# A change to a kernel

A Trainium2 kernel in Tile. Each change is traced through the code before it is run; then its result is given, and at the end why.

## The inputs

From the reference program:

~~~python
D_MODEL = 1024
BATCH = 1
SEQ = 1024
DEPTH = 2
DEC_BATCH = 8
DEC_SEQ = 4
PAST_LEN = 8192
PAGE_SIZE = 128
HEAD_DIM = 64
N_HEADS = D_MODEL // HEAD_DIM
N_GLA = (5 * N_HEADS) // 16
N_RET = (5 * N_HEADS) // 16
N_RWKV = N_HEADS - N_GLA - N_RET
MIX_WIDTH = N_HEADS * HEAD_DIM
RWKV_W = N_RWKV * HEAD_DIM
GLA_DK = HEAD_DIM // 2
GLA_K = N_GLA * GLA_DK
GLA_V = N_GLA * HEAD_DIM
RET_W = N_RET * HEAD_DIM
LORA_W = max(32, int(round(1.8 * D_MODEL ** 0.5 / 32)) * 32)
LORA_A = max(32, int(round(1.8 * D_MODEL ** 0.5 / 32)) * 32)
LORA_G = max(32, int(round(0.6 * D_MODEL ** 0.8 / 32)) * 32)
GLA_LORA = 16
GLA_GATE_NORM = 16.0
CHUNK = 64
D_FF = ((8 * D_MODEL // 3 + 127) // 128) * 128
CONV_W = 3
ALPHA = (2 * DEPTH) ** 0.25
BETA = (8 * DEPTH) ** -0.25
RWKV_GN_EPS = 64e-5
LN_EPS = 1e-5
RMS_EPS = 1e-6
ROPE_BASE = 10000.0
RWKV_SIZES = (RWKV_W, RWKV_W, RWKV_W, LORA_W, LORA_A, LORA_G)
RWKV_COLS = sum(RWKV_SIZES)
GLA_COLS = sum(GLA_SIZES)
~~~

The reference program's inputs, by name, type and shape:

~~~text
x_prompt: float32 [1, 1024, 1024]
x_sample: float32 [8, 4, 1024]
state_rwkv: float32 [2, 8, 6, 64, 64]
state_shift: float32 [2, 8, 1440]
state_gla: float32 [2, 8, 5, 32, 64]
state_ret: float32 [2, 8, 5, 64, 64]
state_conv: float32 [2, 8, 2, 5632]
w_in: float32 [2, 1024, 3696]
rwkv_mu: float32 [2, 1440]
rwkv_w0: float32 [2, 384]
rwkv_bw: float32 [2, 64, 384]
rwkv_a0: float32 [2, 384]
rwkv_ba: float32 [2, 64, 384]
rwkv_bg: float32 [2, 160, 384]
rwkv_kk: float32 [2, 384]
rwkv_ka: float32 [2, 384]
rwkv_rk: float32 [2, 6, 64]
rwkv_lnw: float32 [2, 384]
rwkv_lnb: float32 [2, 384]
gla_bgk: float32 [2, 16, 160]
gla_bgk_b: float32 [2, 160]
gla_norm_w: float32 [2, 64]
w_out: float32 [2, 1024, 1024]
ln1_g: float32 [2, 1024]
ln1_b: float32 [2, 1024]
ln2_g: float32 [2, 1024]
ln2_b: float32 [2, 1024]
ffn_up: float32 [2, 1024, 5632]
ffn_conv_w: float32 [2, 3, 5632]
ffn_conv_b: float32 [2, 5632]
ffn_down: float32 [2, 2816, 1024]
~~~

## The kernel

This version passes the check below. Parts that the changes do not touch are left out, as marked.

~~~python
import math
from contextlib import ExitStack
import numpy as np
import concourse.bass as bass
import concourse.tile as tile
from concourse import mybir
from concourse._compat import with_exitstack
F32 = mybir.dt.float32
F32R = mybir.dt.float32r
I32 = mybir.dt.int32
AF = mybir.ActivationFunctionType
ALU = mybir.AluOpType
PSUM = bass.MemoryType.PSUM
DRAM = bass.MemoryType.DRAM
P = 128
DEPTH = 2
D = 1024
KD = D // P
SEQ = 1024
NSEQ = 8
NSTEP = 4
NS = NSEQ * NSTEP
T = SEQ + NS
PAST = 8192
D_FF = 2816
NJ = D_FF // P
ALPHA = (2 * DEPTH) ** 0.25
NPAIR = 3
NA = 3 + 3 * NPAIR
GW = 320
HOP, STATE, SOLVE = 1.4, 2.5, 30
MID = 0.9
FB, BB = 2, 3
WBUFS = 5
EXPM05 = math.exp(-0.5)
NB = ((0, 384), (384, 384), (768, 288))
TT = [(t // 3, (t % 3) * P, P) for t in range(6)] + [(2, NS, P), (2, NS + P, P), (2, 0, NS)]
TS = 8
PP_MU, PP_W0, PP_A0, PP_KK, PP_KA, PP_RK = 0, 12, 15, 18, 21, 24
PP_LN = 27
PP_CV = 59
NPP = PP_CV + 4 * 2 * NJ
PB_LNW, PB_LNB, PB_GNW, PB_BGK = 0, 384, 768, 832
NPB = 992
CS = {}
# ... lines 46 to 52 left out
NCS = _off
class Event:
    def set(self, after=0.0):
        self.time = Event.clock() + after
    time = None
class Stream:
    def __init__(self, gen):
        self.gen, self.ready, self.event = gen, 0.0, None
    def at(self):
        if self.event is not None and self.event.time is not None:
            self.ready, self.event = self.event.time, None
        return None if self.event is not None else self.ready
    def step(self, clock):
        x = next(self.gen, self)
        if x is self:
            return False
        if isinstance(x, Event):
            self.event = x
        else:
            self.ready = clock() + x
        return True
class Tensor:
    def __init__(self, tc, engine):
        self.tc, self.engine, self.t, self.last = tc, engine, 0.0, None
        Event.clock = self.clock
    def clock(self):
        return self.t
    def order(self, ins, cols, passes):
        ins = ins.ins
        if self.last is not None:
            self.tc.add_manual_dep(ins, self.last.name, mybir.DependencyInfo(mybir.DependencyClass.NoSync, mybir.DependencyReason.DATA),
                                   reason="order of the tensor engine")
        self.last = ins
        self.t += max(0.025, cols * passes / 2400)
    def matmul(self, out, lhsT, rhs, start, stop):
        cols = int(np.prod(rhs.shape[1:]))
        self.order(self.engine.matmul(out, lhsT, rhs, start=start, stop=stop), cols, 4 if rhs.dtype == F32 else 1)
    def transpose(self, out, in_, identity):
        self.order(self.engine.transpose(out, in_, identity), identity.shape[1], 4)
    def run(self, streams, filler):
        streams = list(streams)
        while streams:
            ready = [s for s in streams + filler if s.at() is not None and s.ready <= self.t + 0.02]
            if not ready:
                self.t = min(s.ready for s in streams + filler if s.at() is not None)
                continue
            s = ready[0]
            if not s.step(self.clock):
                (streams if s in streams else filler).remove(s)
@with_exitstack
def step_kernel(ctx: ExitStack, tc: tile.TileContext, xT, wA, wB, wO, wU, wD, pp, pb, lora, bg, bgk, shT, cvT, srw, sgl, srt,
                cst, rot, yT, o_rwp, o_shp, o_glp, o_rtp, o_cvp, o_rws, o_gls, o_rts, depth=DEPTH):
    nc = tc.nc
    V, A, G, TE = nc.vector, nc.scalar, nc.gpsimd, Tensor(tc, nc.tensor)
    run = TE.run
    def pool(name, bufs=1, space=None, stack=ctx):
        kw = {} if space is None else {"space": space}
        return stack.enter_context(tc.tile_pool(name=name, bufs=bufs, reuse_waits="tile", **kw))
    cp = pool("cp")
    xp = pool("xp")
    wp = pool("wp")
    dp = pool("dp", 1, DRAM)
    pg = pool("pg", 3, PSUM)
    cs = cp.tile([P, NCS], F32, name="cs")
    nc.sync.dma_start(cs, cst)
    def C(name, rows=P, r0=0):
        o, w = CS[name]
        return cs[r0:r0 + rows, o:o + w]
    ident = C("id")
    def eps(i, rows=P):
        o = CS["eps"][0] + i
        return cs[:rows, o:o + 1]
    def split(dst_h, dst_l, src, le=None):
        A.copy(dst_h, src)
        (le or G).tensor_tensor(dst_l, src, dst_h.bitcast(F32), ALU.subtract)
    def weight(ap, k, c, per, name, pl=None, bufs=WBUFS):
        out = []
        for a in range(0, k, per):
            n = per * c
            raw = wp.tile([P, 640], F32, tag="wr", name=f"{name}r{a}", bufs=2)[:, :n]
            lo = (pl or wp).tile([P, 512 if pl else 640], F32R, tag="wl", name=f"{name}l{a}", bufs=bufs)[:, :n]
            h = (pl or wp).tile([P, 512 if pl else 640], F32R, tag="wh", name=f"{name}h{a}", bufs=bufs)[:, :n]
            nc.sync.dma_start(raw.rearrange("p (a b) -> p a b", a=per), ap[:, a:a + per])
            split(h, lo, raw)
            out += [(h[:, i * c:(i + 1) * c], lo[:, i * c:(i + 1) * c]) for i in range(per)]
        return out
    def rsqrt(pl, x, mul, add):
        r, n = x.shape
        v, y, t = (pl.tile([P, 12], F32, tag=f"nw{i}", name=f"nw{i}", bufs=2)[:r, :n] for i in range(3))
        V.tensor_scalar(v, x, mul, add, ALU.mult, ALU.add)
        V.tensor_scalar(t.bitcast(I32), v.bitcast(I32), 1, None, ALU.logical_shift_right)
        V.tensor_scalar(y.bitcast(I32), t.bitcast(I32), -1.0, float(0x5f3759df), ALU.mult, ALU.add)
        for _ in range(3):
            V.tensor_tensor(t, y, y, ALU.mult)
            V.scalar_tensor_tensor(t, t, -0.5, v, ALU.mult, ALU.mult)
            V.scalar_tensor_tensor(y, t, 1.5, y, ALU.add, ALU.mult)
        return y
    def mm3(ps, lh, ll, rh, rl, first, last):
        TE.matmul(ps, lh, rh, start=first, stop=False)
        TE.matmul(ps, lh, rl, start=False, stop=False)
        TE.matmul(ps, ll, rh, start=False, stop=last)
    def xtiles(what, n):
        w = NB[n][1]
        return (xp.tile([P, KD, w], F32R, tag=f"xh{n}", name=f"{what}h{n}"), xp.tile([P, KD, w], F32R, tag=f"xl{n}", name=f"{what}l{n}"))
    def gemm_ch(w, xs, n, name):
        ps = pg.tile([P, 512], F32, tag="g", name=name)[:, :NB[n][1]]
        xh, xl = xs[n]
        for k in range(KD):
            mm3(ps, w[k][0], w[k][1], xh[:, k], xl[:, k], k == 0, k == KD - 1)
        return ps
    rkvd = dp.tile([P, 4, NPAIR, T], F32, name="rkvd")
    shd = dp.tile([3, P, T], F32, name="shd")
    tokd = dp.tile([9, P, 7 * GW + 160], F32, name="tokd")
    ydram = dp.tile([9, P, 704], F32, name="ydram")
    xdram = dp.tile([KD, P, T], F32, name="xdram")
    xs = []
    with tc.tile_pool(name="x0", bufs=6, reuse_waits="tile") as x0:
        for n, (o, w) in enumerate(NB):
            hl = xtiles("x", n)
            for k in range(KD):
                raw = x0.tile([P, 384], F32, tag="t", name="x0t")[:, :w]
                nc.scalar.dma_start(raw, xT[k, :, o:o + w])
                split(hl[0][:, k], hl[1][:, k], raw, V if k % 2 else G)
            xs.append(hl)
    for l in range(depth):
        last = l == depth - 1
        lstk = ExitStack()
        lp = lstk.enter_context(tc.tile_pool(name=f"lp{l}", bufs=1, reuse_waits="tile"))
        ppt = lp.tile([P, NPP], F32, tag="ppt", name="ppt")
        nc.scalar.dma_start(ppt, pp[l])
        def pc(i, rows=P, r0=0):
            return ppt[r0:r0 + rows, i:i + 1]
        pbt = lp.tile([P, NPB], F32, name="pbt")
        nc.scalar.dma_start(pbt, pb[l].partition_broadcast(P))
        lneps = lp.tile([P, 1], F32, tag="lneps", name="lneps")
        G.memset(lneps, 1e-5)
        rstk = ExitStack()
        rp = rstk.enter_context(tc.tile_pool(name=f"rp{l}", bufs=1, reuse_waits="tile"))
        pz = rstk.enter_context(tc.tile_pool(name=f"pz{l}", bufs=1, space=PSUM, reuse_waits="tile"))
        pm = rstk.enter_context(tc.tile_pool(name=f"pm{l}", bufs=2, space=PSUM, reuse_waits="tile"))
        lorat = rp.tile([P, 384], F32, name="lorat")
        nc.scalar.dma_start(lorat, lora[l])
        bgt = rp.tile([P, 2, 384], F32, name="bgt")
        nc.scalar.dma_start(bgt[:, 0], bg[l, 0:P])
        nc.scalar.dma_start(bgt[:32, 1], bg[l, P:P + 32])
        bgkt = rp.tile([48, 160], F32, name="bgkt")
        nc.scalar.dma_start(bgkt[32:48], bgk[l])
        sht = rp.tile([P, NA, 8], F32, name="sht")
        nc.scalar.dma_start(sht, shT[l])
        nsh = rp.tile([P, NA, 9], F32, name="nsh")
        plast = rp.tile([P, NA], F32, name="plast")
        dv = rp.tile([P, 24], F32, name="dv")
# ... lines 205 to 208 left out
        rkc = rp.tile([P, NPAIR, 2], F32, name="rkc")
        for j in range(NPAIR):
            V.tensor_scalar(rkc[:, j], C("h2"), pc(PP_RK + j), None, ALU.mult)
        sts = [rp.tile([P, NPAIR, P], F32, tag=f"st{i}", name=f"st{i}") for i in range(2)]
        for t in sts:
            G.memset(t, 0.0)
        def dvc(i, rows=P, r0=0):
            return dv[r0:r0 + rows, i:i + 1]
        def shifted(ps, n, m, dst, rows=P):
            W = NB[n][1]
            t = rp.tile([P, 384], F32, tag="mixt", name="mixt", bufs=1)[:rows, :W]
            mu = pc(PP_MU + m, rows)
            o = 0
            if n == 2:
                o = NS
                p3 = ps[:, 0:NS].rearrange("p (b t) -> p b t", b=8)
                t3 = t[:, 0:NS].rearrange("p (b t) -> p b t", b=8)
                A.activation(t3[:, :, 1:4], p3[:rows, :, 0:3], AF.Copy, scale=mu)
                G.tensor_scalar(t3[:, :, 0], sht[:rows, m], mu, None, ALU.mult)
                V.tensor_copy(nsh[:, m, 1:9], p3[:, :, 3])
                V.tensor_copy(nsh[:, m, 0:1], ps[:, W - 1:W])
            A.activation(t[:, o + 1:W], ps[:rows, o:W - 1], AF.Copy, scale=mu)
            if n == 0:
                G.memset(t[:, 0:1], 0.0)
            else:
                G.tensor_scalar(t[:, o:o + 1], plast[:rows, m:m + 1], mu, None, ALU.mult)
            if n < 2:
                A.copy(plast[:, m:m + 1], ps[:, W - 1:W])
            V.scalar_tensor_tensor(dst, ps[:rows], dvc(m, rows), t, ALU.mult, ALU.add)
        def log_gates(part, gk):
            z = rp.tile([P, T], F32, tag="rn", name="z")[:, :960].rearrange("p (i c) -> p i c", i=6)
            tts = [t for t in range(9) if TT[t][0] in part]
            for i, tt in enumerate(tts):
                n, o, rows = TT[tt]
                c = NB[n][0] + o
                if i % 3 == 0:
                    zp = pg.tile([P, 512], F32, tag="g", name="zp")
                zt = zp[:rows, i % 3 * 160:(i % 3 + 1) * 160]
                TE.matmul(zt, gk[32:48, c:c + rows], bgkt[32:48], start=True, stop=True)
                V.tensor_tensor(z[:rows, i], zt, pbt[:rows, PB_BGK:PB_BGK + 160], ALU.add)
            e = rp.tile([P, 1024], F32, tag="S", name="e")[:, :960].rearrange("p (i c) -> p i c", i=6)
            a = len(tts)
            rg = ((P, 0, a),) if tts[-1] < TS else ((P, 0, a - 1), (NS, a - 1, a))
            for r, a, b in rg:
                A.activation(e[:r, a:b], z[:r, a:b], AF.Abs)
                A.activation(e[:r, a:b], e[:r, a:b], AF.Exp, scale=-1.0)
            for r, a, b in rg:
                A.activation(e[:r, a:b], e[:r, a:b], AF.Ln, bias=eps(3, r))
                V.scalar_tensor_tensor(z[:r, a:b], z[:r, a:b], 0.0, e[:r, a:b], ALU.min, ALU.subtract)
                nc.sync.dma_start(tokd[tts[a]:tts[b - 1] + 1, :r, 960:1120].rearrange("i p c -> p i c"), z[:r, a:b])
        def removal_key(j, k):
            rn = rp.tile([P, T], F32, tag="rn", name="rn")
            for o, W in NB:
                x = rn[:, o:o + W]
                A.activation(x, k[:, o:o + W], AF.Square, scale=pc(PP_KK + j))
                ss = pg.tile([P, 512], F32, tag="g", name="ss")[:, :W]
                TE.matmul(ss, C("bones"), x, start=True, stop=True)
                V.tensor_scalar(x, ss, 1e-24, None, ALU.max)
            A.activation(rn, rn, AF.Ln, scale=65536.0)
            A.activation(rn, rn, AF.Exp, scale=-0.5, bias=eps(4))
            V.scalar_tensor_tensor(rn, k, pc(PP_KK + j), rn, ALU.mult, ALU.mult)
            nc.sync.dma_start(rkvd[:, 2, j], rn)
        PLACE = (0, 1, 3)
        later = None
        w = weight(wA[l, 0], KD, P, 4, "wA0")
        for m in range(NA):
            j, i = divmod(m - 3, 3)
            whole = rp.tile([P, T], F32, tag="kn", name="kn") if m == 2 or m > 3 and i == 1 else None
            wn = weight(wA[l, m + 1], KD, P, 4, f"wA{m + 1}") if m + 1 < NA else weight(wB[l, 0], KD, GW, 2, "wB0")
            for n, (o, W) in enumerate(NB):
                ps = gemm_ch(w, xs, n, f"pa{m}_{n}")
                t = rp.tile([P, 384], F32, tag="mx", name="mx", bufs=2)[:, :W] if whole is None or m == 2 else whole[:, o:o + W]
                if m < 3:
                    rows = P if m < 2 else 32
                    shifted(ps, n, m, t[:rows], rows)
                    if m == 0:
                        A.activation(t[0:64], t[0:64], AF.Tanh)
                    else:
                        A.activation(t[:rows], t[:rows], AF.Tanh, scale=0.5)
                        V.tensor_scalar(t[:rows], t[:rows], 0.5, 0.5, ALU.mult, ALU.add)
                    nc.sync.dma_start(shd[m, :rows, o:o + W], t[:rows])
                    if m == 2:
                        A.copy(whole[32:48, o:o + W], ps[32:48])
                else:
                    shifted(ps, n, m, t)
                    nc.sync.dma_start(rkvd[:, PLACE[i], j, o:o + W], t)
                if n == 0 and later:
                    later()
                    later = None
            w = wn
            if m == 2:
                later = lambda k=whole: (log_gates((0, 1), k), log_gates((2,), k))
            elif whole is not None:
                later = lambda j=j, k=whole: removal_key(j, k)
        nc.sync.dma_start(o_shp[l], nsh)
        def pmt(name):
            return pm.tile([P, 512], F32, tag="m", name=name)
        def pq(name):
            return pz.tile([P, 512], F32, tag="q", name=name)
        class Batch:
            pass
        def rwkv_front(s):
            s.W, s.g, s.t = (NS, 8, 4) if s.smp else (P, 2, 64)
            b, W = s.b, s.W
            cols = slice(768, 768 + NS) if s.smp else slice(b * P + (NS if b >= 6 else 0), (b + 1) * P + (NS if b >= 6 else 0))
            def tmp(tag, w=P, bufs=1, name=None):
                return rp.tile([P, NPAIR, w], F32, tag=tag, name=name or tag, bufs=bufs)
            s.sh = [rp.tile([P, 2, P], F32, tag="sh", name="sh", bufs=3)[:, :, :W], rp.tile([32, P], F32, tag="sg", name="sg", bufs=3)[:, :W]]
            nc.sync.dma_start(s.sh[0], shd[0:2, :, cols].rearrange("i p t -> p i t"))
            nc.sync.dma_start(s.sh[1], shd[2, :32, cols])
            x = rp.tile([P, 3, NPAIR, P], F32, tag="x", name="x", bufs=1)[:, :, :, :W]
            nc.sync.dma_start(x.rearrange("p i j t -> p (i j) t"), rkvd[:, 0:3].rearrange("p i j t -> p (i j) t")[:, :, cols])
            r, k, kkn = (x[:, i] for i in range(3))
            s.v = tmp("v", bufs=2)[:, :, :W]
            nc.sync.dma_start(s.v, rkvd[:, 3, :, cols])
            s.ra, s.bk = tmp("ra", 256, 3), tmp("bk", 256)
            s.p = rp.tile([P, 390], F32, tag="pt", name="pt", bufs=3)[:, 0:NPAIR * s.g * (s.t + 1)].rearrange("p (j c t) -> p j c t", j=NPAIR, c=s.g)
            s.bn = rp.tile([P, 6], F32, tag="bn", name="bn", bufs=2)[:W]
            def pair(x):
                if s.smp:
                    y = x[:, :, 0:2 * W].rearrange("p j (i c t) -> p j i c t", i=2, c=8)
                    return [y[:, :, i] for i in range(2)], lambda j: x[:, j, 0:2 * W]
                y = x.rearrange("p j (c i t) -> p j c i t", i=2, c=2)
                return [y[:, :, :, i] for i in range(2)], lambda j, c: x[:, j, c * P:(c + 1) * P]
            def ct(x):
                return x.rearrange("p j (c t) -> p j c t", c=s.g)
            (ra, s.raj), (bk, s.bkj) = pair(s.ra), pair(s.bk)
            yield 3.0
            zw, za = (pmt(n)[:, 0:NPAIR * W].rearrange("p (j t) -> p j t", j=NPAIR) for n in ("zw", "za"))
            for i, z in enumerate((zw, za)):
                for j in range(NPAIR):
                    hs = slice(i * 64, i * 64 + 64)
                    TE.matmul(z[:, j], lorat[hs, j * P:(j + 1) * P], s.sh[0][hs, 0], start=True, stop=True)
            L, ta, pi = tmp("L")[:, :, :W], tmp("ta")[:, :, :W], tmp("pi")[:, :, :W]
            for j in range(NPAIR):
                A.activation(L[:, j], zw[:, j], AF.Tanh, bias=dvc(12 + j), scale=0.5)
            for j in range(NPAIR):
                A.activation(ta[:, j], za[:, j], AF.Tanh, bias=dvc(15 + j), scale=0.5)
            V.tensor_scalar(L, L, -0.5 * EXPM05, -0.5 * EXPM05, ALU.mult, ALU.add)
            mask = C("scan")[:, 0:NS] if s.smp else C("scan")[:, NS:NS + P]
            for j in range(NPAIR):
                V.tensor_tensor_scan(L[:, j], mask, L[:, j], 0.0, ALU.mult, ALU.add)
            A.activation(pi, L, AF.Exp, scale=-1.0)
            G.memset(s.p[:, :, :, 0:1], 1.0)
            A.activation(s.p[:, :, :, 1:], ct(L), AF.Exp)
            kf = tmp("L", name="kf")[:, :, :W]
            for j in range(NPAIR):
                A.activation(kf[:, j], ta[:, j], AF.Identity, scale=dvc(18 + j), bias=dvc(21 + j))
            G.tensor_tensor(k, kf, k, ALU.mult)
            s.rk = tmp("rk")[:, :, :W]
            G.tensor_tensor(s.rk, r, k, ALU.mult)
            V.scalar_tensor_tensor(ta, ta, 1.0, kkn, ALU.add, ALU.mult)
            for js in [slice(j, j + 1) for j in range(NPAIR)] if s.smp else [slice(0, NPAIR)]:
                V.scalar_tensor_tensor(ra[1][:, js], ct(kkn)[:, js], -1.0, s.p[:, js, :, 0:s.t], ALU.mult, ALU.mult)
                V.scalar_tensor_tensor(bk[0][:, js], ct(ta)[:, js], 0.5, ct(pi)[:, js], ALU.mult, ALU.mult)
                V.tensor_tensor(bk[1][:, js], ct(k)[:, js], ct(pi)[:, js], ALU.mult)
                G.tensor_tensor(ra[0][:, js], ct(r)[:, js], s.p[:, js, :, 1:], ALU.mult)
            yield 8.0
        def rwkv_mid(s):
            W = s.W
            ra, bk = s.raj, s.bkj
            s.gm = rp.tile([P, NPAIR, 512], F32, tag="gm", name="gm", bufs=2)
# ... lines 371 to 391 left out
            s.bkt = rp.tile([P, NPAIR, 256], F32, tag="bkt", name="bkt", bufs=2)
            s.sav = rp.tile([P, 2, 384], F32, tag="sav", name="sav", bufs=2)
            s.vt = rp.tile([P, 384], F32, tag="vt", name="vt", bufs=2)[:W]
# ... lines 395 to 424 left out
        def rwkv_solve(s):
            ns = 6 if s.smp else 24
            gd = dp.tile([24, 1024], F32, tag="gd", name="gd", bufs=2)[:ns]
            ud = dp.tile([24, 1024], F32, tag="ud", name="ud", bufs=2)[:ns]
            def pieces(x):
                x = x.rearrange("q (s t) -> s q t", t=32)
                if s.smp:
                    for j in range(NPAIR):
                        yield s.gm[0:NS, j, 0:P].rearrange("p (h i t) -> p h i t", h=2, i=2)[:, :, 1], x[:, 2 * j:2 * j + 2]
                    return
                g3 = s.gm.rearrange("p j (c t) -> p (j c) t", t=P)
                for d in range(2):
                    yield g3[d * 32:(d + 1) * 32, :, 64 + d * 32:96 + d * 32], x[:, d * 12:d * 12 + 12]
            for g, x in pieces(gd):
                nc.sync.dma_start(x, g)
            N = rp.tile([P, 1024], F32, tag="S", name="N")[:4 * ns]
            nc.sync.dma_start(N, gd.unsqueeze(1).to_broadcast([ns, 4, 1024]))
            N = N.rearrange("p (s t) -> p s t", t=32)
            U = rp.tile([P, 8, 32], F32, tag="U", name="U")[:4 * ns]
            G.tensor_copy(U.rearrange("p s t -> p (s t)"), C("unit", 4 * ns))
            for i in range(31):
                nr = i // 4 + 1
                tm = rp.tile([P, 256], F32, tag="tm", name="tm")[:4 * ns, :nr * (31 - i)].rearrange("p (a b) -> p a b", a=nr)
# ... lines 448 to 454 left out
        def rwkv_merge(s):
# ... lines 456 to 459 left out
            x11 = rp.tile([P, 384], F32, tag="x11", name="x11")
# ... lines 461 to 477 left out
        def rwkv_gate(s):
            gp = pq("gp")
            TE.matmul(gp[:s.W, 0:384], s.sh[0][:, 1], bgt[:, 0], start=True, stop=False)
            TE.matmul(gp[:s.W, 0:384], s.sh[1], bgt[0:32, 1], start=False, stop=True)
            s.gc = rp.tile([P, 384], F32, tag="gc", name="gc")[:s.W]
            A.copy(s.gc, gp[:s.W, 0:384])
        def rwkv_core(Cn, gmc, savc, state, update, ysd):
            C2, w = 2 * Cn, len(gmc) * P
            zy = pz.tile([P, 512], F32, tag="zy", name="zy")
# ... lines 487 to 490 left out
            zs = rp.tile([64, 384], F32, tag="zs", name="zs")[:Cn, :w]
            A.copy(zs, zy[Cn:C2, :w])
            yield HOP
            sp = pz.tile([P, 512], F32, tag="su", name="sp")
# ... lines 495 to 502 left out
        def prompt_chunk(s, c, st, new, ysd):
# ... lines 504 to 506 left out
            def state(zy):
                for j in range(NPAIR):
                    TE.matmul(zy[:, j * P:(j + 1) * P], s.raj(j, c), st[:, j], start=j == 0, stop=False)
            def update():
                up = pz.tile([P, 512], F32, tag="su", name="up")
                for j in range(NPAIR):
                    for h in range(2):
                        hs = slice(h * 64, h * 64 + 64)
                        TE.matmul(up[hs, j * 64:(j + 1) * 64], s.bkt[:, j, c * P + h * 64:c * P + h * 64 + 64],
                                  savc[:, j * P + h * 64:j * P + h * 64 + 64], start=True, stop=True)
                for j in range(NPAIR):
                    for h in range(2):
                        hs = slice(h * 64, h * 64 + 64)
                        V.scalar_tensor_tensor(new[hs, j, hs], up[hs, j * 64:(j + 1) * 64], s.p[hs, j, c, 64:65], new[hs, j, hs], ALU.mult, ALU.add)
            gmc = [s.gm[:, j, c * 256:(c + 1) * 256].rearrange("p (h t) -> p h t", h=2) for j in range(NPAIR)]
            yield from rwkv_core(64, gmc, savc, state, update, ysd)
        def sample_chunk(s, j, ysd):
            sss = rp.tile([P, T], F32, tag="kn", name="ss")
# ... lines 525 to 527 left out
            def state(out):
                am = rp.tile([P, T], F32, tag="rn", name="am")[:, :1024].rearrange("p (h b i t) -> p h b i t", h=2, b=8, i=2)
                for h in range(2):
                    for i in range(2):
                        V.scalar_tensor_tensor(am[:, h, :, i], s.raj(j)[:, i * NS:(i + 1) * NS].unsqueeze(1).to_broadcast([P, 8, NS]),
                                               C("h2")[:, h:h + 1], C("seq").rearrange("p (b t) -> p b t", b=8), ALU.mult, ALU.mult)
                for h in range(2):
                    for b in range(8):
                        TE.matmul(out[:64, h * 64:(h + 1) * 64], am[:, h, b].rearrange("p i t -> p (i t)"), ss[:, b],
                                  start=h == 0 and b == 0, stop=False)
            gmc = s.gm[:64, j, 0:P].rearrange("p (h t) -> p h t", h=2)
            yield from rwkv_core(NS, [gmc], savc, state, lambda: None, ysd)
            up = pz.tile([P, 512], F32, tag="su", name="ups")
            for h in range(2):
# ... lines 542 to 546 left out
                TE.matmul(up[hs, :], s.bkt[:64, j, hs], sx, start=True, stop=True)
            V.tensor_tensor(ss, ss, up.rearrange("p (b v) -> p b v", b=8), ALU.add)
            V.tensor_tensor(ss, ss, s.p[:, j, :, 4:5].to_broadcast([P, 8, 64]), ALU.mult)
            nc.sync.dma_start(o_rws[l, j], ss)
        def rwkv_out(s):
            rows, y = s.W, s.ys[:s.W]
            mv = rp.tile([P, 6, 2], F32, tag="gmv", name="gmv", bufs=2)[:rows]
            def hv(x):
                return x.rearrange("p (h v) -> p h v", v=64)
            def bc(x):
                return x.unsqueeze(2).to_broadcast([rows, 6, 64])
            for h in range(6):
                st = rp.tile([P, 6], F32, tag="gst", name="gst", bufs=2)[:rows]
# ... lines 560 to 572 left out
        for b in (TS, 0, 1, 2, 3, 4, 5, 6, 7):
            s = Batch()
            s.b, s.smp = b, b == TS
            s.fronted, s.mid, s.solved, s.done = (Event() for _ in range(4))
            bt.append(s)
        state_at = [0]
        def fronts():
            for i, s in enumerate(bt):
                if i:
                    yield bt[i - 1].mid
                if i > 2:
                    yield bt[i - 3].done
                yield from rwkv_front(s)
                s.fronted.set()
        def mids():
            for i, s in enumerate(bt):
                yield s.fronted
                if i > 1:
                    yield bt[i - 2].done
                yield from rwkv_mid(s)
        def chains():
            for s in bt:
                yield s.solved
                yield from rwkv_merge(s)
                s.ys = rp.tile([P, 384], F32, tag="ys", name="ys", bufs=2)
                if s.smp:
                    for j in range(NPAIR):
                        yield HOP
                        yield from sample_chunk(s, j, s.ys[:NS, j * P:(j + 1) * P])
                else:
                    for c in range(2):
                        yield HOP if c == 0 else STATE
                        cur = state_at[0]
                        yield from prompt_chunk(s, c, sts[cur], sts[1 - cur], s.ys[c * 64:c * 64 + 64])
                        state_at[0] = 1 - cur
                rwkv_out(s)
                s.done.set()
                yield STATE
            for j in range(NPAIR):
                for h in range(2):
                    hs = slice(h * 64, h * 64 + 64)
                    nc.sync.dma_start(o_rwp[l, j, hs], sts[state_at[0]][hs, j, hs])
        grp = [[Event() for _ in range(9)] for _ in range(7)]
        def group_b(w):
            for gi in range(7):
                wn = None
                for tt, (n, o, rows) in enumerate(TT):
                    ps = pg.tile([P, 512], F32, tag="g", name="gt")
                    xh, xl = xs[n]
                    if tt == 4 and gi < 6:
                        wn = weight(wB[l, gi + 1], KD, GW, 2, f"wB{gi + 1}")
                    for k in range(KD):
                        mm3(ps[:, 0:GW], xh[:, k, o:o + P], xl[:, k, o:o + P], w[k][0], w[k][1], k == 0, k == KD - 1)
                        if k < KD - 1:
                            yield 0
                    t = wp.tile([P, GW], F32, tag="ev", name="ev", bufs=2)[:rows]
                    ps = ps[:rows, 0:GW]
                    if gi in (2, 6):
                        A.activation(t, ps, AF.Tanh, scale=0.5)
                        V.scalar_tensor_tensor(t, t, 1.0, ps, ALU.add, ALU.mult)
                    else:
                        A.copy(t, ps)
                    o_ = gi * GW + (160 if gi > 2 else 0)
                    nc.sync.dma_start(tokd[tt, :rows, o_:o_ + GW], t)
                    grp[gi][tt].set(7.0)
                    yield 0
                w = wn
        filler = [Stream(group_b(w))]
        run([Stream(chains()), Stream(mids()), Stream(fronts())], filler)
        rstk.close()
        gstk = ExitStack()
        gp_ = gstk.enter_context(tc.tile_pool(name=f"gp{l}", bufs=1, reuse_waits="tile"))
        pn = gstk.enter_context(tc.tile_pool(name=f"pn{l}", bufs=1, space=PSUM, reuse_waits="tile"))
        def front(name):
            return pn.tile([P, 512], F32, tag="f", name=name, bufs=FB)
        def back(name):
            return pn.tile([P, 512], F32, tag="b", name=name, bufs=BB)
        class LayerNorm:
            def __init__(self, n, acc, pl, ps):
                W = NB[n][1]
                self.n, self.pl, self.acc, self.ps = n, pl, acc, ps
                self.s1 = pl.tile([P, 384], F32, tag="s1", name="s1", bufs=2)[:, :W]
                self.s2 = pl.tile([P, 384], F32, tag="s2", name="s2", bufs=2)[:, :W]
            def add(self, k):
                acc = self.acc
                if k == 0:
                    A.activation(self.s2, acc[0], AF.Square)
                    return
                sq = self.pl.tile([P, 384], F32, tag="sq", name="sq", bufs=1)[:, :NB[self.n][1]]
                A.activation(sq, acc[k], AF.Square)
                V.tensor_tensor(self.s1, acc[0] if k == 1 else self.s1, acc[k], ALU.add)
                G.tensor_tensor(self.s2, self.s2, sq, ALU.add)
            def finish(self, gcol, out_split, name):
                s1, s2 = self.s1, self.s2
                W = NB[self.n][1]
# ... lines 668 to 684 left out
        def hv(x):
            return x.rearrange("p (h v) -> p h v", v=64)
        def finish(op, rows, dst, gate, nw):
            A.copy(dst, op)
            sq = gp_.tile([P, GW], F32, tag="rsq", name="rsq", bufs=1)[:rows]
            A.activation(sq, dst, AF.Square)
            sm = gp_.tile([P, 5], F32, tag="rsm", name="rsm", bufs=2)[:rows]
            V.tensor_reduce(sm, hv(sq), mybir.AxisListType.X, ALU.add)
            sm = rsqrt(gp_, sm, 1.0 / 64, 1e-6)
            if nw:
                G.tensor_tensor(hv(gate), hv(gate), pbt[:rows, PB_GNW:PB_GNW + 64].unsqueeze(1).to_broadcast([rows, 5, 64]), ALU.mult)
            V.tensor_tensor(hv(dst), hv(dst), sm.unsqueeze(2).to_broadcast([rows, 5, 64]), ALU.mult)
            V.scalar_tensor_tensor(dst, dst, 0.5, gate, ALU.mult, ALU.mult)
        sg = gp_.tile([P, 2, 64], F32, tag="sg", name="sg")
        G.memset(sg, 0.0)
        sr = gp_.tile([P, 3, 64], F32, tag="sr", name="sr")
        G.memset(sr, 0.0)
        seq = C("seq").rearrange("p (b t) -> p b t", b=8)
        def spread(v, h):
            vx = gp_.tile([NS, 8, 64], F32, tag="vx", name="vx", bufs=1)
            V.tensor_tensor(vx, v[:, h * 64:(h + 1) * 64].unsqueeze(1).to_broadcast([NS, 8, 64]),
                            C("row8", NS).unsqueeze(2).to_broadcast([NS, 8, 64]), ALU.mult)
            return vx.rearrange("p b v -> p (b v)")
        class TokenTile:
            pass
        def gla_front(s, tt):
# ... lines 711 to 713 left out
            tk = gp_.tile([P, 1120], F32, tag="tg", name="tg", bufs=2)[:rows]
# ... lines 715 to 724 left out
            E = gp_.tile([P, GW], F32, tag="E", name="E", bufs=1)[:rows]
# ... lines 726 to 729 left out
            s.eb = gp_.tile([P, 2, 8], F32, tag="eb", name="eb", bufs=3)[:, :, :nb]
# ... lines 731 to 738 left out
            s.qT = qT = gp_.tile([P, 8, P], F32, tag="qT", name="qT", bufs=3)[:, :, :rows]
# ... lines 740 to 745 left out
            s.at = at = gp_.tile([P, 5, P], F32, tag="at", name="at", bufs=3)[:rows, :, :rows]
# ... lines 747 to 754 left out
        def gla_back(s, tt, dst):
            rows, smp, qT, at, v, qk, eb = s.rows, s.smp, s.qT, s.at, s.v, s.qk, s.eb
            def hq(h):
                return (slice(0, P), 1 + h, 0) if h < 4 else (slice(0, 32), 5, 1)
            def hk(h):
                return qk[:, P + h * 32:P + h * 32 + 32] if h < 4 else qk[:, 288:320]
# ... lines 761 to 771 left out
            if smp:
                sm_ = gp_.tile([P, 3, 8, 64], F32, tag="sgs", name="sgs")
                nc.scalar.dma_start(sm_[:, 0], sgl[l, 0:P])
                nc.scalar.dma_start(sm_[:32, 1], sgl[l, P:160])
                for h in range(5):
                    hs, iq, g = hq(h)
                    pr_ = P if h < 4 else 32
                    qm = gp_.tile([P, 8, NS], F32, tag="qm", name="qm", bufs=2)
# ... lines 780 to 807 left out
        def ret_front(s, tt):
# ... lines 809 to 811 left out
            tk = gp_.tile([P, 4, GW], F32, tag="tr", name="tr", bufs=2)[:rows]
            nc.sync.dma_start(tk, tokd[tt, :rows, 1120:2400].rearrange("p (i c) -> p i c", i=4))
            s.v, s.gt = tk[:, 0], tk[:, 3]
            rt = gp_.tile([P, 2, GW], F32, tag="rt", name="rt", bufs=2)[:rows]
            nc.sync.dma_start(rt, rot[tt, :rows])
            x = tk[:, 1:3].rearrange("p a c -> p (a c)").rearrange("p (h i d) -> p h i d", i=2, d=32)
            s.qk = qk = gp_.tile([P, 2 * GW], F32, tag="qk", name="qk", bufs=2)[:rows]
# ... lines 819 to 828 left out
            s.qT = qT = gp_.tile([P, 8, P], F32, tag="qT", name="rqT", bufs=3)[:, :, :rows]
# ... lines 830 to 840 left out
            s.at = at = gp_.tile([P, 5, P], F32, tag="at", name="rat", bufs=3)[:rows, :, :rows]
# ... lines 842 to 851 left out
        def ret_back(s, tt, dst):
            rows, smp, qT, at, v, qk = s.rows, s.smp, s.qT, s.at, s.v, s.qk
            def hx(h):
                return (slice(0, 64), 6, slice(0, 64), 2) if h == 4 else (slice(0, P), 2 + h, slice((h % 2) * 64, (h % 2) * 64 + 64), h // 2)
            def hk(h):
                return qk[:, 576:640] if h == 4 else qk[:, 256 + h * 64:320 + h * 64]
# ... lines 858 to 864 left out
            if smp:
                sm_ = gp_.tile([P, 3, 8, 64], F32, tag="sgs", name="srs")
# ... lines 867 to 869 left out
                for h in range(5):
                    hs, iq, _, g = hx(h)
                    g_ = P if g < 2 else 64
                    qm = gp_.tile([P, 8, NS], F32, tag="qm", name="rqm", bufs=2)
# ... lines 874 to 897 left out
        ORDER = (0, 1, 2, 3, 4, 5, TS, 6, 7)
# ... lines 899 to 901 left out
        def fronts(which):
            for i, tt in enumerate(ORDER):
                s = gs[which][i]
                if i > 1:
                    yield gs[which][i - 2].back
                for gi in ((0, 1, 2), (3, 4, 5, 6))[which]:
                    yield grp[gi][tt]
                yield from (gla_front, ret_front)[which](s, tt)
                s.front.set(1.5)
        def gla_backs():
            for i, tt in enumerate(ORDER):
                s = gs[0][i]
                yield s.front
                y = gp_.tile([P, GW], F32, tag="yg", name="yg", bufs=2)[:TT[tt][2]]
                yield from gla_back(s, tt, y)
                nc.sync.dma_start(ydram[tt, :TT[tt][2], 384:704], y)
                s.back.set()
                s.out.set(9.0)
                yield 1.2
        ys = [None] * 3
        yready = [Event() for _ in range(3)]
        def ret_backs():
            for i, tt in enumerate(ORDER):
                s = gs[1][i]
                yield s.front
                s.yt = gp_.tile([P, D], F32, tag="yt", name="yt", bufs=2)[:TT[tt][2]]
                yield gs[0][i].out
                nc.sync.dma_start(s.yt[:, 0:704], ydram[tt, :TT[tt][2]])
                yield from ret_back(s, tt, s.yt[:, 704:1024])
                s.back.set()
                s.out.set(4.5)
                yield 0.8
# ... lines 934 to 952 left out
        def out_proj(n):
            yield yready[n]
            o, W = NB[n]
            acc = [gp_.tile([P, 384], F32, tag="ac", name="ac", bufs=8)[:, :W] for _ in range(KD)]
            ln = LayerNorm(n, acc, gp_, lambda name: pg.tile([P, 512], F32, tag="g", name=name))
            w = weight(wO[l, 0], KD, P, 4, "wO0")
            for m in range(KD):
                wn = weight(wO[l, m + 1], KD, P, 4, f"wO{m + 1}") if m + 1 < KD else None
                xr = gp_.tile([P, 384], F32, tag="xr", name="xr", bufs=2)[:, :W]
                nc.scalar.dma_start(xr, xsrc[m, :, o:o + W])
                ps = pg.tile([P, 512], F32, tag="g", name=f"po{m}")[:, :W]
# ... lines 964 to 971 left out
        def out_projs():
            for n in range(3):
                yield from out_proj(n)
# ... lines 975 to 984 left out
        fp = fstk.enter_context(tc.tile_pool(name=f"fp{l}", bufs=1, reuse_waits="tile"))
        pd = fstk.enter_context(tc.tile_pool(name=f"pd{l}", bufs=5, space=PSUM, reuse_waits="tile"))
        acc = [[fp.tile([P, w], F32, tag=f"acc{n}", name=f"acc{n}", bufs=8) for _ in range(KD)] for n, (o, w) in enumerate(NB)]
        cvt = fp.tile([P, 2 * NJ, 16], F32, tag="cvt", name="cvt")
        nc.scalar.dma_start(cvt, cvT[l])
        ncv = fp.tile([P, 2 * NJ, 18], F32, tag="ncv", name="ncv")
        def up_conv(t, i, n, w, prev):
            W = NB[n][1]
            ps = gemm_ch(w, x1, n, f"pu{t}")
            u = fp.tile([P, 386], F32, tag="u", name="u", bufs=3)
# ... lines 995 to 1010 left out
            c = fp.tile([P, 384], F32, tag=f"c{i}", name="c", bufs=4 if i == 0 else 2)
# ... lines 1012 to 1022 left out
        GRP = 2
        lns = [None] * 3
        xs = [None] * 3
        for g0 in range(0, NJ, GRP):
            hs_, wd_ = [], []
            for j in range(g0, min(g0 + GRP, NJ)):
# ... lines 1029 to 1036 left out
                for n in range(3):
                    c, prev = up_conv(j + NJ, 1, n, w, prev)
                    V.tensor_tensor(c, ca[n], c, ALU.mult)
                    hh = fp.tile([P, NB[n][1]], F32R, tag=f"hh{n}", name="hh", bufs=2)
                    hl_ = fp.tile([P, NB[n][1]], F32R, tag=f"hl{n}", name="hl", bufs=2)
# ... lines 1042 to 1045 left out
            def down(m, n):
                ps = pd.tile([P, 512], F32, tag="d", name="pd")[:, :NB[n][1]]
                for i in range(len(hs_)):
                    mm3(ps, wd_[i][m][0], wd_[i][m][1], hs_[i][n][0], hs_[i][n][1], i == 0, i == len(hs_) - 1)
                if g0 == 0:
                    V.scalar_tensor_tensor(acc[n][m], x1[n][0][:, m].bitcast(F32), ALPHA, ps, ALU.mult, ALU.add)
                    V.scalar_tensor_tensor(acc[n][m], x1[n][1][:, m].bitcast(F32), ALPHA, acc[n][m], ALU.mult, ALU.add)
                else:
                    V.tensor_tensor(acc[n][m], acc[n][m], ps, ALU.add)
# ... lines 1055 to 1060 left out
            for n, (o, W) in enumerate(NB):
                ln = LayerNorm(n, acc[n], fp, lambda name: pd.tile([P, 512], F32, tag="d", name=name))
# ... lines 1063 to 1070 left out
_A_COLS = []
# ... lines 1072 to 1081 left out
_A_COLS = np.array(_A_COLS)
_GL, _RT = 1440, 2416
_r = lambda a, b: list(range(a, b))
_B_COLS = np.array(_r(_GL + 320, _GL + 640)
# ... lines 1086 to 1090 left out
_TOK = np.concatenate([np.arange(768), 1024 + np.arange(NS), np.arange(768, 1024)])
def _pad_cols(a, cols):
    out = np.zeros(a.shape[:-1] + (len(cols),), a.dtype)
    ok = cols >= 0
    out[..., ok] = a[..., cols[ok]]
    return out
def _consts():
    c = np.zeros((P, NCS), np.float64)
    def put(name, a):
        o, w = CS[name]
        a = np.asarray(a, np.float64).reshape(a.shape[0], -1)
        assert a.shape[1] == w, (name, a.shape)
        c[:a.shape[0], o:o + w] = a
# ... lines 1104 to 1108 left out
    put("rkmask", np.tile(np.concatenate([s <= t, s < t], 1), (2, 1)) * 1.0)
    s, t = np.arange(NS)[:, None], np.arange(NS)[None]
    blk = s // 4 == t // 4
    put("rkmask_s", np.tile(np.concatenate([blk & (s <= t), blk & (s < t)], 1), (2, 1)) * 1.0)
    sq = (np.arange(8)[:, None] == np.arange(NS)[None] // 4) * 1.0
    put("seq", np.tile(sq.reshape(1, -1), (P, 1)))
    put("row8", np.tile(sq.T, (4, 1)))
# ... lines 1116 to 1125 left out
    put("scan", np.tile(np.concatenate([np.arange(NS) % 4 != 0, np.arange(P) % 64 != 0]) * 1.0, (P, 1)))
    put("eps", np.tile(np.array([[64e-5, 1e-6, math.log(32 ** -0.5), 1.0, 8 * math.log(2.0)]]), (P, 1)))
# ... lines 1128 to 1138 left out
    slots = [(0, h) for h in range(4)] + [(1, h) for h in range(4)] + [(0, 4), (1, 4)]
    for tt in range(9):
        rows = TT[tt][2]
# ... lines 1142 to 1153 left out
def host_inputs(inp):
    f = {k: np.asarray(v) for k, v in inp.items()}
    L = DEPTH
    x = np.concatenate([f["x_prompt"].reshape(SEQ, D), f["x_sample"].reshape(NS, D)])[_TOK]
    d = {"xT": x.T.reshape(KD, P, T)}
    def tiles(w, m):
        return w.reshape(L, KD, P, m, -1).transpose(0, 3, 2, 1, 4)
    d["wA"] = tiles(_pad_cols(f["w_in"], _A_COLS), NA)
    d["wB"] = tiles(f["w_in"][..., _B_COLS], 7)
# ... lines 1163 to 1183 left out
OUTS = {"yT": (KD, P, T), "o_rwp": (DEPTH, 3, P, 64), "o_shp": (DEPTH, P, NA, 9), "o_glp": (DEPTH, 160, 64), "o_rtp": (DEPTH, 320, 64),
        "o_cvp": (DEPTH, P, 2 * NJ, 18), "o_rws": (DEPTH, 3, P, 8, 64), "o_gls": (DEPTH, 160, 8, 64), "o_rts": (DEPTH, 320, 8, 64)}
def host_outputs(o):
    L = DEPTH
# ... lines 1188 to 1201 left out
def kernel(**inputs):
# ... lines 1203 to 1206 left out
    for name, a in host_inputs(inputs).items():
        arrays[f"in_{name}_dram"] = a
        args[name] = nc.dram_tensor(f"in_{name}_dram", a.shape, mybir.dt.from_np(a.dtype), kind="ExternalInput").ap()
    for name, shape in OUTS.items():
        args[name] = nc.dram_tensor(f"out_{name}_dram", shape, F32, kind="ExternalOutput").ap()
# ... lines 1212 to 1216 left out
~~~

## The check

Each version is built for the chip and then run in the instruction-level simulator with its race detector on. The run must end, and the outputs must be finite and agree with the reference within bounds. A version can fail by a data race, a semaphore race, a deadlock, NaN or inf, wrong values, a read of memory that it has not written, or a refusal by the build. The simulator fills memory that was never written with NaN and refuses most reads of bytes that still belong to an earlier tile. Tile gives a tile its slot at its first write; tiles of one tag take their slots in the order in which the code first writes them, while other ready work may be reordered; a deadlock over slots is found when the kernel is built.

## Change 1, to the kernel above

~~~diff
--- before.py
+++ after.py
@@ -160,20 +160,28 @@
         for k in range(KD):
             mm3(ps, w[k][0], w[k][1], xh[:, k], xl[:, k], k == 0, k == KD - 1)
         return ps
+    def gemm_steps(w, xs, n, name):
+        ps = pg.tile([P, 512], F32, tag="g", name=name)[:, :NB[n][1]]
+        xh, xl = xs[n]
+        for k in range(KD):
+            mm3(ps, w[k][0], w[k][1], xh[:, k], xl[:, k], k == 0, k == KD - 1)
+            if k < KD - 1:
+                yield 0
+        return ps
     rkvd = dp.tile([P, 4, NPAIR, T], F32, name="rkvd")
     shd = dp.tile([3, P, T], F32, name="shd")
     tokd = dp.tile([9, P, 7 * GW + 160], F32, name="tokd")
     ydram = dp.tile([9, P, 704], F32, name="ydram")
     xdram = dp.tile([KD, P, T], F32, name="xdram")
     xs = []
-    with tc.tile_pool(name="x0", bufs=6, reuse_waits="tile") as x0:
-        for n, (o, w) in enumerate(NB):
-            hl = xtiles("x", n)
-            for k in range(KD):
-                raw = x0.tile([P, 384], F32, tag="t", name="x0t")[:, :w]
-                nc.scalar.dma_start(raw, xT[k, :, o:o + w])
-                split(hl[0][:, k], hl[1][:, k], raw, V if k % 2 else G)
-            xs.append(hl)
+    def x_block(n, pl):
+        o, w = NB[n]
+        hl = xtiles("x", n)
+        for k in range(0, KD, 2):
+            raw = pl.tile([P, 2, 384], F32, tag="ra", name="x0t", bufs=3)[:, :, :w]
+            nc.scalar.dma_start(raw, xT[k:k + 2, :, o:o + w].rearrange("k p t -> p k t"))
+            split(hl[0][:, k:k + 2], hl[1][:, k:k + 2], raw, V if k % 4 else G)
+        xs.append(hl)
     for l in range(depth):
         last = l == depth - 1
         lstk = ExitStack()
@@ -242,6 +250,8 @@
                 n, o, rows = TT[tt]
                 c = NB[n][0] + o
                 if i % 3 == 0:
+                    if i:
+                        yield
                     zp = pg.tile([P, 512], F32, tag="g", name="zp")
                 zt = zp[:rows, i % 3 * 160:(i % 3 + 1) * 160]
                 TE.matmul(zt, gk[32:48, c:c + rows], bgkt[32:48], start=True, stop=True)
@@ -256,51 +266,62 @@
                 A.activation(e[:r, a:b], e[:r, a:b], AF.Ln, bias=eps(3, r))
                 V.scalar_tensor_tensor(z[:r, a:b], z[:r, a:b], 0.0, e[:r, a:b], ALU.min, ALU.subtract)
                 nc.sync.dma_start(tokd[tts[a]:tts[b - 1] + 1, :r, 960:1120].rearrange("i p c -> p i c"), z[:r, a:b])
-        def removal_key(j, k):
+        def removal_key(part, j, k):
             rn = rp.tile([P, T], F32, tag="rn", name="rn")
-            for o, W in NB:
-                x = rn[:, o:o + W]
-                A.activation(x, k[:, o:o + W], AF.Square, scale=pc(PP_KK + j))
+            for n in part:
+                o, W = NB[n]
+                A.activation(rn[:, o:o + W], k[:, o:o + W], AF.Square, scale=pc(PP_KK + j))
+            for n in part:
+                yield
+                o, W = NB[n]
                 ss = pg.tile([P, 512], F32, tag="g", name="ss")[:, :W]
-                TE.matmul(ss, C("bones"), x, start=True, stop=True)
-                V.tensor_scalar(x, ss, 1e-24, None, ALU.max)
+                TE.matmul(ss, C("bones"), rn[:, o:o + W], start=True, stop=True)
+                V.tensor_scalar(rn[:, o:o + W], ss, 1e-24, None, ALU.max)
+            a, b = NB[part[0]][0], sum(NB[part[-1]])
+            rn, k = rn[:, a:b], k[:, a:b]
             A.activation(rn, rn, AF.Ln, scale=65536.0)
             A.activation(rn, rn, AF.Exp, scale=-0.5, bias=eps(4))
             V.scalar_tensor_tensor(rn, k, pc(PP_KK + j), rn, ALU.mult, ALU.mult)
-            nc.sync.dma_start(rkvd[:, 2, j], rn)
+            nc.sync.dma_start(rkvd[:, 2, j, a:b], rn)
         PLACE = (0, 1, 3)
-        later = None
-        w = weight(wA[l, 0], KD, P, 4, "wA0")
-        for m in range(NA):
-            j, i = divmod(m - 3, 3)
-            whole = rp.tile([P, T], F32, tag="kn", name="kn") if m == 2 or m > 3 and i == 1 else None
-            wn = weight(wA[l, m + 1], KD, P, 4, f"wA{m + 1}") if m + 1 < NA else weight(wB[l, 0], KD, GW, 2, "wB0")
-            for n, (o, W) in enumerate(NB):
-                ps = gemm_ch(w, xs, n, f"pa{m}_{n}")
-                t = rp.tile([P, 384], F32, tag="mx", name="mx", bufs=2)[:, :W] if whole is None or m == 2 else whole[:, o:o + W]
-                if m < 3:
-                    rows = P if m < 2 else 32
-                    shifted(ps, n, m, t[:rows], rows)
-                    if m == 0:
-                        A.activation(t[0:64], t[0:64], AF.Tanh)
+        shifted_in = [Event() for _ in NB]
+        def group_a(part):
+            later = []
+            ms = [0, 1, 2] + [3 + 3 * j + i for i in (1, 0, 2) for j in range(NPAIR)]
+            w = weight(wA[l, 0], KD, P, 4, "wA0")
+            for q, m in enumerate(ms):
+                j, i = divmod(m - 3, 3)
+                whole = rp.tile([P, T], F32, tag="kn", name="kn") if m == 2 or m > 3 and i == 1 else None
+                for n in part:
+                    o, W = NB[n]
+                    if n == part[-1]:
+                        wn = weight(wA[l, ms[q + 1]], KD, P, 4, f"wA{ms[q + 1]}") if q + 1 < NA else None
+                    ps = yield from gemm_steps(w, xs, n, f"pa{m}_{n}")
+                    t = rp.tile([P, 384], F32, tag="mx", name="mx", bufs=2)[:, :W] if whole is None or m == 2 else whole[:, o:o + W]
+                    if m < 3:
+                        rows = P if m < 2 else 32
+                        shifted(ps, n, m, t[:rows], rows)
+                        if m == 0:
+                            A.activation(t[0:64], t[0:64], AF.Tanh)
+                        else:
+                            A.activation(t[:rows], t[:rows], AF.Tanh, scale=0.5)
+                            V.tensor_scalar(t[:rows], t[:rows], 0.5, 0.5, ALU.mult, ALU.add)
+                        nc.sync.dma_start(shd[m, :rows, o:o + W], t[:rows])
+                        if m == 2:
+                            A.copy(whole[32:48, o:o + W], ps[32:48])
                     else:
-                        A.activation(t[:rows], t[:rows], AF.Tanh, scale=0.5)
-                        V.tensor_scalar(t[:rows], t[:rows], 0.5, 0.5, ALU.mult, ALU.add)
-                    nc.sync.dma_start(shd[m, :rows, o:o + W], t[:rows])
-                    if m == 2:
-                        A.copy(whole[32:48, o:o + W], ps[32:48])
-                else:
-                    shifted(ps, n, m, t)
-                    nc.sync.dma_start(rkvd[:, PLACE[i], j, o:o + W], t)
-                if n == 0 and later:
-                    later()
-                    later = None
-            w = wn
-            if m == 2:
-                later = lambda k=whole: (log_gates((0, 1), k), log_gates((2,), k))
-            elif whole is not None:
-                later = lambda j=j, k=whole: removal_key(j, k)
-        nc.sync.dma_start(o_shp[l], nsh)
+                        shifted(ps, n, m, t)
+                        nc.sync.dma_start(rkvd[:, PLACE[i], j, o:o + W], t)
+                    yield 0
+                    if later and next(later[0], later) is later:
+                        later.pop(0)
+                w = wn
+                if m == 2:
+                    later.append(log_gates(part, whole))
+                elif whole is not None:
+                    later.append(removal_key(part, j, whole))
+            for n in part:
+                shifted_in[n].set(6.0)
         def pmt(name):
             return pm.tile([P, 512], F32, tag="m", name=name)
         def pq(name):
@@ -570,7 +591,7 @@
             V.tensor_tensor(y, y, s.gc, ALU.mult)
             nc.sync.dma_start(ydram[s.b, :rows, 0:384], y)
         bt = []
-        for b in (TS, 0, 1, 2, 3, 4, 5, 6, 7):
+        for b in (0, 1, 2, 3, 4, 5, TS, 6, 7):
             s = Batch()
             s.b, s.smp = b, b == TS
             s.fronted, s.mid, s.solved, s.done = (Event() for _ in range(4))
@@ -582,6 +603,7 @@
                     yield bt[i - 1].mid
                 if i > 2:
                     yield bt[i - 3].done
+                yield shifted_in[min(s.b // 3, 2)]
                 yield from rwkv_front(s)
                 s.fronted.set()
         def mids():
@@ -637,7 +659,19 @@
                     grp[gi][tt].set(7.0)
                     yield 0
                 w = wn
-        filler = [Stream(group_b(w))]
+        def groups():
+            yield from group_a((1, 2))
+            nc.sync.dma_start(o_shp[l], nsh)
+            yield from group_b(weight(wB[l, 0], KD, GW, 2, "wB0"))
+        first = Stream(group_a((0,)))
+        if l == 0:
+            x_block(0, rp)
+            for _ in range(12):
+                first.step(TE.clock)
+            x_block(1, rp)
+            x_block(2, rp)
+        run([first], [])
+        filler = [Stream(groups())]
         run([Stream(chains()), Stream(mids()), Stream(fronts())], filler)
         rstk.close()
         gstk = ExitStack()
~~~

### Trace

1. The diff, hunk by hunk.
 - `gemm_steps`: a generator form of `gemm_ch`, using PSUM tag "g" of `pg`, with seven `yield 0` per product.
 - `x_block` replaces the `x0` pool. It uses tag "ra", shape [P, 2, 384], bufs 3, in the pool passed in, and loads two k rows per DMA.
 - `log_gates` becomes a generator and yields before its second `zp`.
 - `removal_key(part, j, k)`: a generator covering only the blocks in `part`. It squares, yields, multiplies per block, then does Ln/Exp/multiply and the DMA.
 - `group_a(part)`: the order of m changes, `later` becomes a queue, and events `shifted_in` are added.
 - Batches: TS moves to seventh place, and `fronts` waits on `shifted_in`.
 - `groups()` becomes the filler. Layer 0 loads x inside `rp`, after some steps of `first`.

2. `x_block`. `raw` holds 2·384·4 = 3072 bytes per partition. `tmp("ra", 256, 3)` holds 3·256·4 = 3072 with the same bufs, so tag "ra" does not grow. `xT[k:k + 2, ...]` rearranged to p k t has a contiguous last dim and puts partitions in dim 0 on the SBUF side. k takes 0, 2, 4, 6, covering all eight rows of `xh` and `xl`. The engines are G, V, G, V on SBUF operands, which is legal. Twelve steps of `first` are 8 for m=0 (seven inside the product, one after) and 4 in m=1. Both use only `xs[0]`, which is already appended.

3. Does `log_gates` with a part index correctly? Part (0,): `tts` = 0, 1, 2, no yield, `rg` = ((P, 0, 3),). Part (1, 2): `tts` = 3..8, a yield at i = 3, `rg` = ((P,0,5),(NS,5,6)), and the DMAs go to tokd[3:8] and tokd[8:9]. These columns of `whole` were written in that part. The indices hold.

4. The order of m is `[0, 1, 2] + [3 + 3 * j + i for i in (1, 0, 2) ...]` = 0, 1, 2, 4, 7, 10, 3, 6, 9, 5, 8, 11. `whole` exists at m = 2, 4, 7, 10, now four in a row. Its tile is `rp.tile([P, T], F32, tag="kn", name="kn")` in a pool with bufs=1, so there is one slot. Before the change a product without `whole` stood between any two (3; 5, 6; 8, 9), and `later()` ran in it.

5. The `later` queue for part (0,), one `next` per m, placed after `shifted` and before the append:
 - m=4: log_gates finishes; rk0 (reads kn of m=4) appended.
 - m=7: rk0 squares and yields; rk1 appended.
 - m=10: rk0 does `ss` and finishes; rk2 appended.
 - m=3: rk1 squares.
 - m=6: rk1 does `ss` and finishes.
 - m=9: rk2 squares. m=5: rk2 finishes.
 The queue empties, so no work is lost.

6. Is writing kn(4) before the code's reads of kn(2) already fatal? The write in `shifted` is the V `scalar_tensor_tensor(dst, ...)`. It waits for the release of kn(2), whose last readers are the `zt` matmuls. Those sit on the tensor engine after pa4_0 and need one "g" slot. Slots in use: pa4_0 and zp, 2 of 3. Other ready work may be reordered, so the matmuls run, kn(2) is freed and the V write follows. This one resolves.

7. rk0: kn(7) waits for rk0's last read, `V.scalar_tensor_tensor(rn, k, ...)`, which follows `ss`. `TE.order` chains every tensor instruction to the previous one, so `ss` of rk0 comes after the whole of pa10_0. Held "g" slots: pa7_0 (its V reader needs kn(7)), pa10_0, then ss. That is exactly 3 of the 3 in `pool("pg", 3, PSUM)`. ss runs, rk0 finishes, kn(4) is released, kn(7) is written and pa7_0 is freed. It fits with none to spare.

8. rk1: can kn(10) be written? `dst` of m=10 needs the release of kn(7), and rk1's last read of kn(7) follows `ss` of rk1, which is coded after pa6_0.
 - pa10_0 stays held: its V reader writes kn(10).
 - mixt(10) stays held: `tag="mixt", bufs=1`, read by that same V instruction.
 - pa3_0: its readers include `A.activation(t[:, o + 1:W], ...)` writing mixt(3) and the V instruction reading it. mixt(3) needs mixt(10)'s slot, so pa3_0 stays held.
 - pa6_0: mixt(6) comes after mixt(3), so it stays held.
 - `ss` of rk1 comes next in tag "g" and needs a fourth slot.

9. Can any reordering break this? `ss` cannot pass pa3_0 or pa6_0: tag "g" tiles take slots in code order, and the manual dependency chain fixes the tensor order too. mixt(3) cannot pass mixt(10) for the same tag reason. The V instruction of m=10 is the only write of kn(10) for n=0 and is the sole release of mixt(10). The cycle is: V(10) → release of kn(7) → rk1's last multiply → ss(rk1) → a "g" slot → V(10), or V(3) or V(6), both behind mixt(10). It is closed on every schedule. Timing does not enter, since only `first` runs here.

10. Does part (1, 2) show the same independently? There rk0 squares at m=7 n=1, does its first ss at m=7 n=2 and its second at m=10 n=1. kn(7) is not writable until rk0 ends. pa7_1, pa7_2 and pa10_1 hold three "g" slots, with mixt blocked behind pa7_1's V reader, and the second ss would need a fourth. The same cycle arises again.

11. Remaining places. `plast` written for n=0 in the first part is read for n=1 in the second, in code order and per column m, so it holds. `shifted_in[min(s.b // 3, 2)]` gives 0, 0, 0, 1, 1, 1, 2, 2, 2 in the new batch order. Index 1 is set by the filler without waiting on any stream, so `run` itself does not starve. o_shp is written after all of `nsh`. `rn` slices in `removal_key` stay inside the part's columns, and each is written by the square before `bones` reads it. `rwkv_merge`, `rwkv_mid` and `rwkv_solve` are partly left out; nothing above depends on them.

12. Weighing: the slot cycle on "kn", "mixt" and "g" in the first pass of layer 0 is certain and is met while the kernel is built. No shape or space fault was found that would come sooner. The forecast is a deadlock reported by the build.

Verdict before the run: it deadlocks (chance of passing: 4 in 100).

### Result

The version deadlocked.

~~~text
DeadlockException: Deadlock detected!
Tile pt_2890 (needed by I-2954, InstMemset from kernel.py::373) is waiting for a slot of tag 'pt' (without tag= or offset=, a tile's tag is its name) of pool 'rp0' (bufs=3); all of that tag's slots are held by pt_1277, pt_1723, pt_834.
Tile U_1538 (needed by I-1539, InstTensorCopy from kernel.py::465) is waiting for a slot of tag 'U' (without tag= or offset=, a tile's tag is its name) of pool 'rp0' (bufs=1); all of that tag's slots are held by U_1096.
Tile kn_427 (needed by I-469, InstTensorScalarPtr from kernel.py::245) is waiting for a slot of tag 'kn' (without tag= or offset=, a tile's tag is its name) of pool 'rp0' (bufs=1); all of that tag's slots are held by kn_381.
Tile mixt_516 (needed by I-517, InstActivation from kernel.py::238) is waiting for a slot of tag 'mixt' (without tag= or offset=, a tile's tag is its name) of pool 'rp0' (bufs=1); all of that tag's slots are held by mixt_465.
Tile ss_568 (needed by I-569, InstMatmult from kernel.py::89) is waiting for a slot of tag 'g' of pool 'pg' (bufs=3); all of that tag's slots are held by pa10_0_440, pa3_0_490, pa6_0_536.
Tile wA8h4_629 (needed by I-631, InstTensorCopy from kernel.py::126) is waiting for a slot of tag 'wh' of pool 'wp' (bufs=5); all of that tag's slots are held by wA5h0_577, wA5h4_583, wA8h0_623, wA9h0_526, wA9h4_532.
Tile wA11r4_678 (needed by I-681, InstDMACopy from kernel.py::135) is waiting for a slot of tag 'wr' of pool 'wp' (bufs=2); all of that tag's slots are held by wA11r0_672, wA8r4_627.
If the tiles on a line above must be live at the same time, raise bufs= for their tag or give some of them another tag.
  line 1246, in kernel: with tile.TileContext(nc, schedule_with_timeline_sim=True) as tc:
~~~

## Trying a fix

Step 8 found this: kn_427 (m=10) awaits kn_381 (m=7), mixt_516 awaits mixt_465, and ss_568 awaits pa10_0_440, pa3_0_490 and pa6_0_536, all of "g". The U, pt and weight lines follow. Making j the outer loop of `ms` restores two products between key products.

~~~diff
--- before.py
+++ after.py
@@ -288,5 +288,5 @@
         def group_a(part):
             later = []
-            ms = [0, 1, 2] + [3 + 3 * j + i for i in (1, 0, 2) for j in range(NPAIR)]
+            ms = [0, 1, 2] + [3 + 3 * j + i for j in range(NPAIR) for i in (1, 0, 2)]
             w = weight(wA[l, 0], KD, P, 4, "wA0")
             for q, m in enumerate(ms):
~~~

The order becomes 4, 3, 5, 7, 6, 8, 10, 9, 11. A removal key takes two steps in part (0,) and three in part (1, 2), so each ends before the next "kn" write and the queue empties. The tightest spot is m=4 in part (1, 2): pa4_1, pa4_2 and one zp at a time fill three "g" slots, which suffices. No space is added. The moved sample batch meets left-out lines, the main remaining risk. Chance of passing: 79 in 100.

The patched version passed the check.

The run confirms for the check, not on a chip, that the new `ms` order removes the cycle. The patch cures the fault at its source and gives up taking all key products first. The three-slot count in part (1, 2) held in the one build. There m=4 still directly follows m=2, both on "kn"; a product without `whole` between them would leave more room.

## Why change 1 failed

The deciding rule comes from Tile's slot behaviour: tiles of one tag take slots in code order, and a slot comes back only after its tile's last use. A reader coded after the next write of a one-slot tag must therefore be able to run while that write and the work behind it hold their slots. Before the change, `later()` ran inside a product without `whole`, so each reader was coded before the next write of "kn".

On a chip. The build stops while the instructions are being ordered, so no program exists and nothing reaches a chip.

The trace in hindsight. Steps 8 and 9 decided it. Step 7's claim that the key of m = 4 still fits in three slots is borne out by the failing run, since that build got as far as the tile of m = 10.

Step 1 is wrong on one side point: it says layer 0 loads x "after some steps of `first`", but `x_block(0, rp)` stands before those steps, and only blocks 1 and 2 come after them.

Step 10's second cycle, in part (1, 2), is supported by the code but was not reached by the failing build. The patched version lacks it, because the key of m = 4 there squares at m = 3 n = 1 and ends at m = 5 n = 1, before m = 7 writes "kn".

To carry over. When deferred work is split into generator steps or the loop that drives it is reordered, find for each tag with few slots where the last use of a tile is coded. Where the first write of the tile that needs its slot is coded earlier, count in every tag the slots held by that write's own product and by the work stuck behind it, and add the slots that the last use and the steps leading to it still need.
